# A change to a kernel

A Trainium2 kernel in Tile. Each change is traced through the code before it is run; then its result is given, and at the end why.

## The inputs

From the reference program:

~~~python
D_MODEL = 1024
BATCH = 1
SEQ = 512
DEPTH = 1
SSM_WIDTH = D_MODEL // 2
SSM_GROUP = 16
SSM_GROUPS = SSM_WIDTH // SSM_GROUP
SSM_STATE = 64
SSM_CHUNK_MAX = 512
DT_MIN = 1e-3
DT_MAX = 1e-1
ATTN_HEADS = 8
HEAD_DIM = 64
ATTN_WIDTH = ATTN_HEADS * HEAD_DIM
IDX_HEADS = 8
IDX_DIM = 64
IDX_SCALE = (IDX_HEADS * IDX_DIM) ** -0.5
TOPK_MAX = 256
Q_BLOCK = 128
RMS_EPS = 1e-6
IN_WIDTHS = (
    SSM_WIDTH,
    SSM_WIDTH,
    ATTN_WIDTH,
    HEAD_DIM,
    HEAD_DIM,
    ATTN_WIDTH,
    IDX_HEADS * IDX_DIM,
    IDX_DIM,
    IDX_HEADS,
    D_MODEL,
    D_MODEL,
)
IN_COLS = sum(IN_WIDTHS)
IN_SPLITS = tuple(int(s) for s in np.cumsum(IN_WIDTHS)[:-1])
N_HEADS = 16
HEAD_DIM_2 = D_MODEL // N_HEADS
D_ATTN = N_HEADS * HEAD_DIM_2
BLOCK_Q = 128
SB_SCALE = HEAD_DIM_2 ** -0.5
POOL_WINDOWS = (2, 4, 8, 16)
N_POOL_GROUPS = len(POOL_WINDOWS)
D_POOL = D_MODEL
POOL_GROUP_DIM = D_POOL // N_POOL_GROUPS
IN_COLS_2 = sum(SPLITS)
EPS = 1e-6
def setup_inputs(seed=0):
    out = dict(first_inputs(seed))
    for name, value in second_inputs(seed + 1).items():
        if name != "x":
            out[name + "_2"] = value
    return out
def setup_inputs(seed=0):
    import zlib
    import numpy as np
    out = dict(_drawn_inputs(seed))
    spreads = {}
    factors = {'norm_g': 8.0,
     'b_mod': 8.0,
     'a_re': 64.0,
     'a_im': 64.0,
     'b_re': 64.0,
     'b_im': 64.0,
     'c_re': 64.0,
     'c_im': 64.0,
     'log_dt': 64.0,
     'b_glu': 30.366,
     'final_g': 2.806,
     'norm_gain_2': 5.691,
     'b_ada_2': 8.0,
     'pool_scale_2': 5.416}
    for name, (base, spread) in spreads.items():
        noise = np.random.default_rng([zlib.crc32(name.encode()), seed]).standard_normal(out[name].shape)
        drawn = base * np.exp(spread * noise) if base else spread * noise
        out[name] = __import__('jax').numpy.asarray(drawn.astype(out[name].dtype))
    for name, factor in factors.items():
        out[name] = (out[name] * factor).astype(out[name].dtype)
    return out
~~~

## The kernel

This version passes the check below. Parts that the changes do not touch are left out, as marked.

~~~python
import math
from collections import deque
from contextlib import ExitStack
import numpy as np
import concourse.bacc as bacc
import concourse.bass as bass
import concourse.tile as tile
from concourse import mybir
from concourse._compat import with_exitstack
from concourse.bass_utils import run_bass_kernel_spmd
F32 = mybir.dt.float32
F32R = mybir.dt.float32r
BF = mybir.dt.bfloat16
I32 = mybir.dt.int32
AF = mybir.ActivationFunctionType
OP = mybir.AluOpType
PSUM = bass.MemoryType.PSUM
DRAM = bass.MemoryType.DRAM
D = 1024
S = 512
EPS = 1e-6
NEG = -1.0e30
# ... lines 23 to 30 left out
OFF = {0: 0, 1: 512, 3: 896, 2: 1024}
# ... lines 32 to 35 left out
NVEC = 84
# ... lines 37 to 40 left out
    def add(self):
        i = len(self.items)
        self.items.append(self.ws.add([self.w[i * 256:(i + 1) * 256, self.a:self.a + D]], 2, [None],
                                      order=False)[0][0])
        self.ws.order.append(self)
    def step(self):
        ws, V = self.ws, self.ws.nc.vector
# ... lines 48 to 62 left out
class Weights:
    LIVE = 3
    def __init__(self, nc, raws, his, los, new_acc):
        self.nc, self.raws, self.his, self.los, self.new_acc = nc, raws, his, los, new_acc
        self.items, self.raw, self.parts, self.order, self.uses = [], {}, {}, [], {}
# ... lines 68 to 70 left out
    def add(self, srcs, K, cuts, uses=1, order=True, own=None):
        i = len(self.items)
        self.items.append((srcs, K, sum(x.shape[1] for x in srcs), cuts))
        self.left.append(len(cuts))
        ids = [(i, j) for j in range(len(cuts))]
        for p in ids:
            self.uses[p] = uses
            if own:
                self.own[p] = own
        if order:
            self.order += ids
        return ids
    def load(self, upto=10 ** 9):
        while self.loaded < min(upto, len(self.items)) and self.loaded - self.used < 2:
            i = self.loaded
            srcs, K, n, _ = self.items[i]
            t = self.raws.tile([128, 2048], F32, name="raw")[:, :K * n].rearrange("p (k n) -> p k n", k=K)
# ... lines 88 to 100 left out
    def split(self, p):
        i, j = p
        ks, cs = self.items[i][3][j]
# ... lines 104 to 143 left out
class Tables:
    SETS = {AF.Exp: LOGEXP, AF.Ln: LOGEXP, AF.Silu: "silu_and_others", AF.Sin: "silu_and_others",
            AF.Sigmoid: "sigmoid_and_others", AF.Gelu_apprx_tanh: "gelu_apprx_tanh_and_others"}
    def __init__(self, tc):
        self.tc, self.set, self.load, self.phase = tc, None, None, []
    def after(self, later, earlier):
# ... lines 150 to 152 left out
    def __call__(self, out, x, func, **kw):
        s = self.SETS[func]
        if s != self.set:
            load = self.tc.nc.scalar.preload_act_table_set(s)
            for i in self.phase or ([self.load] if self.load else []):
                self.after(load, i)
            self.set, self.load, self.phase = s, load, []
        i = self.tc.nc.scalar.activation(out, x, func, **kw)
        self.after(i, self.load)
        self.phase.append(i)
# ... lines 163 to 168 left out
def tile_two_hybrid_blocks(ctx: ExitStack, tc: tile.TileContext, A: dict, out: bass.AP):
    nc = tc.nc
    TAB = Tables(tc)
    V, ACT, G, PE = nc.vector, nc.scalar, nc.gpsimd, nc.tensor
    const = ctx.enter_context(tc.tile_pool(name="const", bufs=1))
    raws = ctx.enter_context(tc.tile_pool(name="raws", bufs=2))
    his = ctx.enter_context(tc.tile_pool(name="his", bufs=3))
    los = ctx.enter_context(tc.tile_pool(name="los", bufs=3))
    qp = ctx.enter_context(tc.tile_pool(name="qp", bufs=1))
    fp = ctx.enter_context(tc.tile_pool(name="fp", bufs=4))
    sm = ctx.enter_context(tc.tile_pool(name="sm", bufs=2))
    accp = ctx.enter_context(tc.tile_pool(name="accp", bufs=1))
    dr = ctx.enter_context(tc.tile_pool(name="dr", bufs=1, space=DRAM))
    pj = ctx.enter_context(tc.tile_pool(name="pj", bufs=2, space=PSUM))
# ... lines 183 to 190 stand in the diff
    def Q2(i, dt=F32):
        return Q(i, "p (b f) -> p b f", dt, b=2)
    def f1(name="f1", dt=F32, n=S):
        return fp.tile([128, n], dt, name=name, tag="f1")
    def tps():
        return tp.tile([128, 512], F32, name="tps")
    def split(h, l, src):
        ACT.copy(h, src)
        V.tensor_sub(l, src, h.bitcast(F32))
    def bc(t, n):
        return t.unsqueeze(len(t.shape)).to_broadcast(list(t.shape) + [n])
    def run(g):
        for _ in g:
            pass
    X = [Q2(0), Q2(1)]
    for tb in range(4):
        nc.sync.dma_start(X[tb // 2][:, tb % 2], A["x"][0, tb * 128:(tb + 1) * 128])
    ident = const.tile([128, 128], F32)
    G.memset(ident, 0.0)
    G.affine_select(ident, ident, pattern=[[-1, 128]], base=0, channel_multiplier=1,
# ... lines 211 to 239 stand in the diff
            src = src[0]
        a = o // 40 and 40
        (G if a else ACT).dma_start(vrs[a][o - a:o - a + n], src[:n * 128].rearrange("(a b) -> a b", b=128))
    wm = A["w_mod"][0].rearrange("(k p) n -> p k n", p=128)
    mods = [Q(i, "p (s k n) -> p s k n", s=2, k=8) for i in (3, 4, 7, 10, 11, 12, 17, 6)]
# ... lines 245 to 251 left out
    def cuts(K, widths):
        o, r = 0, []
        for w in widths:
            r.append((slice(0, K), slice(o, o + w)))
# ... lines 256 to 264 left out
    KH = [(slice(0, 4), slice(0, 256)), (slice(4, 8), slice(0, 256))]
    def pair(a, b):
        t = {}
        def get():
            if not t:
                t[0] = [Q(i, "p (k n) -> p k n", F32R, k=8) for i in (a, b)]
# ... lines 271 to 274 left out
    cs = const.tile([128, 16], F32)
    c1, c2 = cs[:, 0:8], cs[:, 8:16]
    W = {}
    W["kw"] = ws.add([w_in[:, 2688:2760], w_in[:, 1536:1664]], 8, cuts(8, (72, 128)))
    W["qi"] = ws.add([w_in[:, 2176:2432]], 8, cuts(8, (128, 128)), own=pair(8, 9))
    W["qi"] += units(w_in, 2432, 256)
# ... lines 281 to 305 left out
    W["k2"], W["q2"], W["z2"] = [], [], []
    ZP = (0, 0, 0, 0, 0, 0, 0, 4, 4)
    for m in range(-1, 9):
        if m < 7:
            c = (m + 1) * 128
            k, q = ws.add([w_in2[:, D + c:D + c + 128], w_in2[:, c:c + 128]], 8, cuts(8, (128, 128)))
            W["k2"].append(k)
            W["q2"].append(q)
        for _ in range(ZP[m] if m >= 0 else 0):
            c = 3 * D + len(W["z2"]) * 128
            W["z2"] += ws.add([w_in2[:, c:c + 128]], 8, cuts(8, (128,)))
# ... lines 317 to 338 left out
    ws.load(2)
    load_mod(3)
    load_mod(4)
    ws.step()
    ws.step()
# ... lines 344 to 350 stand in the diff
    CW = scr[:, 1024:2048].rearrange("p (r j e n) -> p r j e n", r=2, j=4, e=2)
    vc = const.tile([128, NVEC], F32)
    for a, b in ((0, 40), (40, NVEC)):
        tv = tps()
        PE.transpose(tv[:, :b - a], vrs[a][:b - a], ident[:b - a, :b - a])
# ... lines 356 to 358 left out
    def modcols(m):
        acc = m.finish()
        ps = tps()
        for j in range(8):
            PE.matmul(ps[:, j:j + 1], acc[:, j * 128:(j + 1) * 128], ones[:, 0:1], start=True, stop=True)
        return ps[:, :8]
    def modscale(m, gain, bias, dst):
        V.tensor_add(dst, modcols(m), vc[:, bias + 8:bias + 16])
        V.scalar_tensor_tensor(dst, dst, 1.0, vc[:, gain:gain + 8], op0=OP.add, op1=OP.mult)
    def modshift(m, bias, dst):
        V.tensor_add(dst, modcols(m), vc[:, bias:bias + 8])
    def modgate(m, bias, gain, gf):
# ... lines 371 to 374 left out
        for j in range(2):
            ps = tps()
            PE.matmul(ps, ones, acc[:, j * 512:(j + 1) * 512], start=True, stop=True)
            V.tensor_add(g[:, j * 512:(j + 1) * 512], ps, g[:, j * 512:(j + 1) * 512])
    def sumsq(x, ss):
        junk = f1("junk", BF, D)[:, :x.shape[1]]
        ACT.activation(junk, x, AF.Square, accum_out=ss)
    def rsqrt(v):
        n = v.shape[1]
        r0 = sm.tile([128, n], F32, name="r0", tag=f"r0{n}")
        TAB(r0, v, AF.Ln)
        TAB(r0, r0, AF.Exp, scale=-0.5)
        t = sm.tile([128, n], F32, name="rt", tag=f"rt{n}")
        V.tensor_mul(t, r0, r0)
        V.scalar_tensor_tensor(t, t, -0.5, v, op0=OP.mult, op1=OP.mult)
        V.scalar_tensor_tensor(r0, t, 1.5, r0, op0=OP.add, op1=OP.mult)
        return r0
    def exp_exact(dst, src):
        shp = list(src.shape)
        key = "x".join(str(z) for z in shp[1:])
        nm = sm.tile(shp, F32, name="ex_t", tag="ext" + key, bufs=1)
        kk = sm.tile(shp, F32, name="ex_k", tag="exk" + key, bufs=1)
        x = sm.tile(shp, F32, name="ex_x", tag="exx" + key, bufs=1)
        V.tensor_scalar(x, src, 88.0, -88.0, op0=OP.min, op1=OP.max)
        V.tensor_scalar(nm, x, 1.0 / math.log(2.0), MAGIC + 127.0, op0=OP.mult, op1=OP.add)
        V.tensor_scalar(kk, nm, MAGIC + 127.0, None, op0=OP.subtract)
# ... lines 401 to 405 left out
        V.tensor_scalar(nm.bitcast(I32), nm.bitcast(I32), 23, None, op0=OP.logical_shift_left)
        V.scalar_tensor_tensor(dst, kk, 1.0, nm, op0=OP.add, op1=OP.mult)
    def reduce_angle(r, th, k):
        V.tensor_scalar(k, th, 1.0 / TWO_PI, MAGIC, op0=OP.mult, op1=OP.add)
        V.tensor_scalar(k, k, MAGIC, None, op0=OP.subtract)
# ... lines 411 to 419 left out
    T = {}
    A16 = dict(a=16, d=8)
    PADQ = "p (a d q) -> p a d q"
    def s5_params():
# ... lines 424 to 427 left out
        ps = tps()
# ... lines 429 to 434 left out
        def st(nm, shp=(16,)):
            return sm.tile([128] + list(shp), F32, name=nm, bufs=1)
# ... lines 437 to 444 left out
        th, tk, sn, co = st("th", (2, 16)), st("tk", (2, 16)), st("sn"), st("co")
# ... lines 446 to 489 left out
        T.update(PR=PR, PI=PI, NR=NR, bd=bd, bb=bb, th=th, mg=mg, st=st)
# ... lines 491 to 512 left out
        V.tensor_scalar(phh, phi, 384.0, None, op0=OP.add)
        V.tensor_scalar(phh, phh, 384.0, None, op0=OP.subtract)
# ... lines 515 to 520 left out
        V.tensor_tensor(x0, bc(phh, 64), cb, op=OP.mult)
        V.tensor_scalar(x1, x0, 1.0 / TWO_PI, MAGIC, op0=OP.mult, op1=OP.add)
        V.tensor_scalar(x1, x1, MAGIC, None, op0=OP.subtract)
# ... lines 524 to 526 left out
        V.tensor_tensor(x2, bc(phl, 64), cb, op=OP.mult)
# ... lines 528 to 540 left out
        T.update(E=E, coef=coef, Cr=Cr, Ci=Ci, nCi=nCi)
        yield
    def s5_bat():
        BA = T["BA"]
        BAT = [Q(4, "p (a x) -> p a x", a=16), Q(5, "p (a x) -> p a x", a=16)]
        T["BAT"] = BAT
        for r in range(2):
            for q4 in range(4):
                ps = tps()
                for j in range(4):
                    a = q4 * 4 + j
                    PE.transpose(ps[:, j * 128:(j + 1) * 128], BA[r][:, a].rearrange("p d q -> p (d q)"), ident)
                ACT.copy(BAT[r][:, q4 * 4:(q4 + 1) * 4], ps.rearrange("p (a x) -> p a x", a=4))
                yield
    def s5_w():
        Cr, Ci, PR, PI, NR = T["Cr"], T["Ci"], T["PR"], T["PI"], T["NR"]
        WR, WI = Q(6, PADQ, **A16), Q(7, PADQ, **A16)
        tq = T["tqw"]
# ... lines 559 to 564 left out
        G.tensor_tensor(WR, WR, tq, op=OP.subtract)
        outer(WI, Ci, NR)
        outer(tq, Cr, PI)
        G.tensor_tensor(WI, WI, tq, op=OP.subtract)
        T.update(WR=WR, WI=WI)
    def s5_scan(h):
        U, BAT, E, coef = T["U"], T["BAT"], T["E"], T["coef"]
        ps = big.tile([128, 1536], F32, name="big")
        sv = ps[:, :1024].rearrange("p (r a c) -> p r a c", r=2, a=8)
        a0 = 8 * h
        for a in range(8):
            for r in range(2):
                for g in range(2):
                    PE.matmul(sv[g * 64:(g + 1) * 64, r, a], BAT[r][:, a0 + a, g * 64:(g + 1) * 64],
                              U[:, 2 * (a0 + a) + g], start=True, stop=True)
        yield
        if h == 0:
            T["SP"] = Q(9, "p (r a c) -> p r a c", r=2, a=16)
            T["H"] = Q(0, "p (r a c) -> p r a c", r=2, a=16)
            G.memset(T["H"][:, :, :, 0:1], 0.0)
        SP, H = T["SP"], T["H"]
        er, ei = E[:, 0, a0:a0 + 8], E[:, 1, a0:a0 + 8]
        f2 = lambda z: z.rearrange("p a c -> p (a c)")
        for r in range(2):
            o = SP[:, r, a0:a0 + 8]
            t = f1("rot").rearrange("p (a c) -> p a c", a=8)
            V.tensor_mul(o, sv[:, r], er)
            V.tensor_mul(t, sv[:, 1 - r], ei)
            V.tensor_tensor(o, o, t, op=OP.subtract if r else OP.add)
            V.tensor_tensor_scan(f2(o), f2(coef[:, a0:a0 + 8]), f2(o), 0.0, op0=OP.mult, op1=OP.add)
            yield
        er, ei = er[:, :, :63], ei[:, :, :63]
        for r in range(2):
            o = H[:, r, a0:a0 + 8, 1:]
            t = f1("rot").rearrange("p (a c) -> p a c", a=8)[:, :, :63]
            G.tensor_tensor(o, SP[:, r, a0:a0 + 8, :63], er, op=OP.mult)
            G.tensor_tensor(t, SP[:, 1 - r, a0:a0 + 8, :63], ei, op=OP.mult)
            G.tensor_tensor(o, o, t, op=OP.add if r else OP.subtract)
# ... lines 603 to 613 stand in the diff
                a = q4 * 4 + j
                o = ps[:32, j * 128:(j + 1) * 128]
                PE.matmul(o[:, :16], bd[:, 0, a], Cr[:, a], start=True, stop=False)
                PE.matmul(o[:, :16], bd[:, 1, a], nCi[:, a], start=False, stop=True)
                PE.matmul(o[:, 16:], bd[:, 0, a], WR[:, a, :7].rearrange("p d q -> p (d q)"), start=True, stop=False)
# ... lines 619 to 624 stand in the diff
                (ACT if g else G).dma_start(KF[g][d * 16:(d + 1) * 16, :, 128 - n:],
                                            ks[g * 16:(g + 1) * 16, :, :n])
        yield
    def s5_y():
        U, KF, WR, WI, H = T["U"], T["KF"], T["WR"], T["WI"], T["H"]
        Y = Q(10, "p (g c) -> p g c", g=32)
        for b in range(2):
            ps = [tps(), tps()]
# ... lines 633 to 644 stand in the diff
            yield
        yv = yd.rearrange("(g p) (j c) -> j p g c", p=16, j=8)
        for j in range(8):
            ACT.dma_start(yv[j], Y[j * 16:(j + 1) * 16])
        yt = Q4(3)
        G.dma_start(yt, yd.rearrange("(b p) f -> p b f", p=128))
        T["yt"] = yt
        yield
    def s5_gelu():
        yt = T["yt"]
        for b in range(4):
            xr = f1("xr")
# ... lines 657 to 667 stand in the diff
                yield
        T["ya"] = (Rows([yh]), Rows([yl]))
    ss4 = sm.tile([128, 4], F32, name="ss4", bufs=1)
    for tb in range(4):
        sumsq(X[tb // 2][:, tb % 2], ss4[:, tb:tb + 1])
    V.tensor_scalar(ss4, ss4, 1.0 / D, EPS, op0=OP.mult, op1=OP.add)
    r4 = rsqrt(ss4)
    for tb in range(4):
        xt = X[tb // 2][:, tb % 2]
        if tb % 2:
            V.tensor_scalar(xt, xt, r4[:, tb:tb + 1], None, op0=OP.mult)
        else:
            ACT.mul(xt, xt, r4[:, tb:tb + 1])
    gs = const.tile([128, 8], F32)
    sh = const.tile([128, 8], F32)
    hh, hl = Rows([Q4(13, F32R), Q4(14, F32R)]), Rows([Q4(15, F32R), Q4(16, F32R)])
    warm = tps()
    for i in range(24):
        PE.matmul(warm, ntri, hw, start=True, stop=True)
    macc = Q(2, "p (f s n) -> p f s n", f=8, s=2)
    pmod = aop.tile([128, 512], F32, name="ao")
    for f in range(8):
        px = tps()
        for tb in range(4):
            PE.transpose(px[:, tb * 128:(tb + 1) * 128], X[tb // 2][:, tb % 2, f * 128:(f + 1) * 128], ident)
# ... lines 693 to 700 left out
        for i in range(2):
            PE.matmul(pm[:, i:i + 1], acc[:, i], ones[:, 0:1], start=True, stop=True)
# ... lines 703 to 706 left out
        hf = f1("hf")
        ACT.activation(hh[f], px, AF.Identity, scale=g, bias=b)
        ACT.activation(hf, px, AF.Identity, scale=g, bias=b)
        G.tensor_tensor(hl[f], hf, hh[f].bitcast(F32), op=OP.subtract)
        if f < 4:
            ws.step()
    with tc.issue_after(ws.last):
# ... lines 714 to 716 left out
        for r, nm in enumerate(("b_re", "b_im")):
            nc.sync.dma_start(bt[:, r], A[nm][0].rearrange("(a b) n p -> (b n) a p", b=2))
        for r, nm in enumerate(("c_re", "c_im")):
            for e in range(2):
                nc.sync.dma_start(CW[:, r, :, e], A[nm][0].rearrange("(j g) p n -> (g p) j n", g=8))
    def unit(p, xh, xl, post, m0=0, M=128, ps=None):
        h, l = ws.get(p)
        K = h.shape[1]
        if ps is None:
            ps = pj.tile([128, S], F32, name="pj")
        for k in range(K):
            a, b = h[:, k, m0:m0 + M], l[:, k, m0:m0 + M]
            PE.matmul(ps[:M], a, xh[k], start=k == 0, stop=False)
            PE.matmul(ps[:M], a, xl[k], start=False, stop=False)
            PE.matmul(ps[:M], b, xh[k], start=False, stop=k == K - 1)
            if k == K // 2 - 1:
                yield
        ws.done(p)
        ws.ahead()
        post(ps)
        yield
    def unit_t(parts, tb, xh, xl, post):
        ps = pj.tile([128, 256], F32, name="pj")
        t = slice(tb * 128, (tb + 1) * 128)
        for i, p in enumerate(parts):
            h, l = ws.get(p)
            for k in range(4):
                a, b = xh[4 * i + k][:, t], xl[4 * i + k][:, t]
                PE.matmul(ps, a, h[:, k], start=i == k == 0, stop=False)
                PE.matmul(ps, b, h[:, k], start=False, stop=False)
                PE.matmul(ps, a, l[:, k], start=False, stop=i == 1 and k == 3)
            ws.done(p)
        ws.ahead()
        post(ps)
        yield
# ... lines 752 to 754 left out
        def add(self, g):
            self.q.append(g)
# ... lines 757 to 766 left out
    F = Fill()
    xd = dr.tile([512, 512], F32, name="xd")
    yd = dr.tile([512, 512], F32, name="yd")
    gad = dr.tile([1024, 512], F32, name="gad")
    gbd = dr.tile([1024, 512], F32, name="gbd")
    zad = dr.tile([1024, 512], F32, name="zad")
# ... lines 773 to 788 stand in the diff
        V.tensor_copy(wiT, p2[:, :288].rearrange("p (t x) -> p t x", t=4)[:, :, 64:])
    def post_kv(ps):
        t = f1("kv")
        V.tensor_copy(t, ps)
        G.dma_start(kD[0:64], t[0:64])
        G.dma_start(kD[64:128], t[0:64])
        p2 = tps()
# ... lines 796 to 803 stand in the diff
            ACT.copy(t, ps)
            ACT.dma_start(d[i * 128:(i + 1) * 128], t)
        return post
    def post_xa(i):
        def post(ps):
            t = f1("xa")
            ACT.copy(t.rearrange("p (j c) -> p j c", j=8), ps.rearrange("p (c j) -> p j c", j=8))
            ACT.dma_start(xd[i * 128:(i + 1) * 128], t)
        return post
    def scores(qb):
        N = 128 * (qb + 1)
# ... lines 815 to 823 stand in the diff
            if h == 0:
                V.tensor_scalar(s, r[:, :N], w, None, op0=OP.mult)
            else:
                V.scalar_tensor_tensor(s, r[:, :N], w, s, op0=OP.mult, op1=OP.add)
            if h % 2:
                yield
        dg = s[:, qb * 128:]
        G.affine_select(dg, dg, pattern=[[-1, 128]], base=0, channel_multiplier=1,
                        compare_op=OP.is_ge, fill=-1.0e38)
    def topk(qb):
        N = 128 * (qb + 1)
        o = QOFF[qb]
        s = bias[:, o:o + N]
        for r in range(16):
            m8 = sm.tile([128, 8], F32, name="m8")
            V.max(m8, s)
            V.match_replace(s, m8, s, -3.0e38)
            if r % 2:
                yield
        V.tensor_scalar(s, s, -2.0e38, NEG, op0=OP.is_gt, op1=OP.mult)
    F.add(unit(W["kw"][0], hh, hl, post_kiwi, M=72))
# ... lines 845 to 852 stand in the diff
                    compare_op=OP.is_ge, fill=NEG)
    def chainit(*gs):
        for g in gs:
            yield from g
    def weave(n, *strands):
        for i in range(n):
            F.half()
            for g, first, every, steps in strands:
                if i >= first and (i - first) % every == 0:
                    for _ in range(steps):
                        next(g, None)
    def once(f):
        f()
        yield
    F.drain()
    T["tqw"] = Q(0, PADQ, **A16)
    sp5 = chainit(s5_params(), once(s5_ba), s5_e(), once(s5_w))
    for i in range(4):
        F.add(unit(W["xa"][i], hh, hl, post_xa(i)))
    weave(8, (sp5, 0, 1, 1))
    run(sp5)
    U = Q(3, "p (g c) -> p g c", g=32)
    T["U"] = U
# ... lines 876 to 878 left out
    for i in range(8):
        F.add(unit(W["ga"][i], hh, hl, spill(gad, i)))
    sg = chainit(scores(1), scores(2), scores(3))
    tk = chainit(topk(1), topk(2), topk(3))
    weave(6, (sg, 0, 1, 2), (tk, 4, 1, 1))
    run(sg)
    bat = s5_bat()
# ... lines 886 to 900 stand in the diff
    for i in range(4):
# ... lines 902 to 919 stand in the diff
                V.tensor_tensor_reduce(L[:, o:o + N], z[:, o:o + N], bias[:, o:o + N], 1.0, -3.0e38,
                                       op0=OP.add, op1=OP.max, accum_out=mx[:, qb:qb + 1])
            nm = sm.tile([128, 4], F32, name="nm")
            V.tensor_scalar(nm, mx, -0.125, None, op0=OP.mult)
            den = sm.tile([128, 4], F32, name="dn")
            for qb, o, N in blocks:
                TAB(L[:, o:o + N], L[:, o:o + N], AF.Exp, scale=0.125, bias=nm[:, qb:qb + 1],
                               accum_out=den[:, qb:qb + 1])
            state[h] = (L, den)
        def norm(h):
            L, den = state[h]
            rc = sm.tile([128, 4], F32, name="rc")
            V.reciprocal(rc, den)
            for qb, o, N in blocks:
                V.tensor_scalar(L[:, o:o + N], L[:, o:o + N], rc[:, qb:qb + 1], None, op0=OP.mult)
        def tr(h):
            L, _ = state.pop(h)
            pt = Q((9, 7, 8, 4)[h % 4])
            PT[h % 2] = pt
            for kbs, o, n in (((0,), 0, 512), ((1, 3), 512, 512), ((2,), 1024, 256)):
                ps = tps()
                for kb in kbs:
                    for qb in range(kb, 4):
                        c = OFF[kb] + (qb - kb) * 128 - o
                        PE.transpose(ps[:, c:c + 128], L[:, QOFF[qb] + kb * 128:QOFF[qb] + kb * 128 + 128], ident)
                if kbs == (0,):
                    ACT.copy(pt[:, o:o + n], ps[:, :n])
                else:
                    V.tensor_copy(pt[:, o:o + n], ps[:, :n])
        def av(h):
            ao = aop.tile([128, 512], F32, name="ao")
            for kb in range(4):
                for e in range(2):
                    PE.matmul(ao[e * 64:(e + 1) * 64, kb * 128:], vT[:, kb],
                              PT[e][:, OFF[kb]:OFF[kb] + 512 - 128 * kb], start=kb == 0, stop=kb == 3)
            V.tensor_mul(zb[:, h // 2], ao, zb[:, h // 2])
        for h in range(9):
            if h < 8:
                logits(h)
            yield
# ... lines 960 to 963 left out
            yield
# ... lines 965 to 971 left out
    for i in range(8):
        F.add(unit(W["gb"][i], hh, hl, spill(gbd, i)))
    gg = None
    gs2 = const.tile([128, 8], F32)
    sh2 = const.tile([128, 8], F32)
    modscale(W["scale2"], 40, 48, gs2)
    for i in range(16):
# ... lines 979 to 983 left out
        if i == 4:
            gg = s5_gelu()
            next(gg)
        elif i in (6, 8):
            next(gg)
# ... lines 989 to 995 stand in the diff
            t = ysg[i] = f1("sg")
            TAB(t, ps, AF.Sigmoid, bias=vc[:, 68 + i:69 + i])
        return post
    def glu_a(i):
        def post(ps):
            t = ysg.pop(i)
            V.scalar_tensor_tensor(t, ps, vc[:, 64 + i:65 + i], t, op0=OP.add, op1=OP.mult)
            V.tensor_mul(t, t, za[:, i])
            split(ph[:, i], pl[:, i], t)
        return post
    for i in range(4):
        p = W["glu"][i]
        F.add(unit(p, yh, yl, glu_b(i), 128))
        F.add(unit(p, yh, yl, glu_a(i), 0))
# ... lines 1010 to 1013 left out
    run(hg)
    bh, bl = Q4(14, F32R), Q4(4, F32R)
    for i in range(4):
        split(bh[:, i], bl[:, i], zb[:, i])
    GA, GB = Rows([Q4(8), Q4(9)]), Rows([Q4(6), Q4(7)])
# ... lines 1019 to 1025 stand in the diff
    mh, ml = Rows([Q4(15, F32R), Q4(16, F32R)]), Rows([Q4(10, F32R), Q4(11, F32R)])
    def post_b(i):
        def post(ps):
            TAB(GB[i], GB[i], AF.Sigmoid)
            V.tensor_mul(GB[i], ps, GB[i])
        return post
    def post_a(i):
        def post(ps):
            TAB(GA[i], GA[i], AF.Sigmoid)
            V.tensor_mul(GA[i], ps, GA[i])
            V.tensor_add(GA[i], GA[i], GB[i])
            split(mh[i], ml[i], GA[i])
        return post
    for i in range(8):
        pa, pb = W["ab"][i // 2]
        m0 = (i % 2) * 128
        F.add(unit(pb, bh, bl, post_b(i), m0))
# ... lines 1043 to 1049 stand in the diff
            t = f1("rs", n=256)
            V.tensor_mul(t, ps, GF[:, s])
            x = X[tb // 2][:, tb % 2, s]
            V.tensor_add(x, t, x)
        return post
    H2h, H2l = Rows([Q4(13, F32R), Q4(14, F32R)]), Rows([Q4(3, F32R), Q4(4, F32R)])
    XG = Q2(17)
    A_B = (slice(0, 768), slice(768, D))
    def normed(x, xg, gain):
        ss = sm.tile([128, 2, 2], F32, name="ss", tag="ss")
        for i, s in enumerate(A_B):
# ... lines 1061 to 1063 left out
            if i == 0:
                yield
        v = sm.tile([128, 2], F32, name="v")
# ... lines 1067 to 1071 left out
    def chain(tb):
        y, xg = X[tb // 2][:, tb % 2], XG[:, tb % 2]
        r = yield from normed(y, xg, GF[:, D:])
# ... lines 1075 to 1077 left out
        yield
        t = slice(tb * 128, (tb + 1) * 128)
        for j in range(2):
            ps = tps()
            for f in range(4):
                PE.transpose(ps[:, f * 128:(f + 1) * 128], y[:, (j * 4 + f) * 128:(j * 4 + f + 1) * 128], ident)
            hf = f1("hf").rearrange("p (b f) -> p b f", b=4)
            for f in range(4):
                c = j * 4 + f
                ACT.activation(H2h[c][:, t], ps[:, f * 128:(f + 1) * 128], AF.Identity,
# ... lines 1088 to 1090 left out
            G.tensor_tensor(H2l.t[j][:, :, t], hf, H2h.t[j][:, :, t].bitcast(F32), op=OP.subtract)
        yield
    for c in range(2):
        for tb in range(4):
            F.add(unit_t(W["out"][c], tb, mh, ml, residual(c, tb)))
            if c == 0 and tb == 0:
                modgate(W["gate"], A["b_mod"][0], A["final_g"], GF)
# ... lines 1098 to 1100 left out
    def post_v(c, tb):
        return lambda ps: ACT.copy(V2[tb // 2][:, tb % 2, c * 256:(c + 1) * 256], ps)
# ... lines 1103 to 1109 left out
    V2 = [Q2(6), Q2(7)]
    for tb in range(4):
        if tb == 1:
            next(cg[3])
        for c in (0, 1):
            F.add(unit_t(W["v2"][c], tb, H2h, H2l, post_v(c, tb)))
        F.drain()
    for c in (2, 3):
        for tb in range(4):
# ... lines 1119 to 1163 stand in the diff
                          V2[kb // 2][:, kb % 2, m * 128 + e * 64:m * 128 + (e + 1) * 64],
# ... lines 1165 to 1173 stand in the diff
            V.tensor_copy(t, ps)
            G.dma_start(d[i * 128:(i + 1) * 128], t)
# ... lines 1176 to 1182 stand in the diff
    for m in range(9):
        if m < 7:
            kqunits(m + 1)
        for i in range(ZP[m]):
            i = next(zi)
            F.add(unit(W["z2"][i], H2h, H2l, spill_v(zad, i)))
        n, done = len(F.q) * 2, 0
        for i in range(6):
# ... lines 1191 to 1195 left out
            if i % 3 == 2 and 1 <= h <= 16:
                stick_w(h - 1)
            t = min(n, n * (i + 1) // 5)
            F.half(t - done)
            done = t
# ... lines 1201 to 1206 stand in the diff
    for g in range(4):
        V.tensor_scalar(adj[:, g], adj[:, g], float(2 << g), None, op0=OP.min)
    V.reciprocal(adj, adj)
    for g in range(4):
        V.tensor_scalar(adj[:, g], adj[:, g], float(2 << g), None, op0=OP.mult)
    up = Q(16)
# ... lines 1213 to 1215 left out
    dd = Q4(2, F32R)
    PAH, PAL = Rows([Q4(10, F32R), Q4(11, F32R)]), Rows([Q4(12, F32R), Q4(5, F32R)])
    PBH, PBL = Rows([Q4(6, F32R), Q4(7, F32R)]), Rows([Q4(17, F32R), Q4(15, F32R)])
# ... lines 1219 to 1223 left out
    def post_u(g, e):
        def post(ps):
            u = uu[0]
            ACT.copy(u[:, 16:], ps)
            cur = u
            for lv in range(g + 1):
                nx = uu[1 + lv % 2]
                d = 1 << lv
                G.tensor_tensor(nx[:, 16:], cur[:, 16:], cur[:, 16 - d:16 + S - d], op=OP.add)
                cur = nx
            V.tensor_mul(cur[:, 16:32], cur[:, 16:32], adj[:, g])
            V.scalar_tensor_tensor(cur[:, 16:], cur[:, 16:], 1.0 / (2 << g), u[:, 16:], op0=OP.mult, op1=OP.subtract)
            split(dd[:, e], dd[:, 2 + e], cur[:, 16:])
        return post
    def post_zp(i):
        def post(ps):
            z = zs[i] = f1("zs")
            TAB(z, ps, AF.Silu)
        return post
    def post_pool(i):
        def post(ps):
            z = zs.pop(i)
            V.scalar_tensor_tensor(z, ps, vc[:, 76 + i:77 + i], z, op0=OP.mult, op1=OP.mult)
            split(PBH[i], PBL[i], z)
        return post
    for g in range(4):
        for e in range(2):
            F.add(unit(W["u"][2 * g + e], H2h, H2l, post_u(g, e)))
        for e in range(2):
            F.add(unit(W["zp"][2 * g + e], H2h, H2l, post_zp(2 * g + e)))
        for e in range(2):
            F.add(unit(W["pool"][g], Rows([dd[:, 0:2]]), Rows([dd[:, 2:4]]), post_pool(2 * g + e), e * 128))
# ... lines 1256 to 1260 left out
    M = Rows([Q4(8), Q4(9)])
    SG = Q4(16)
    GF = Q(2)
    X = [Q2(0), Q2(1)]
# ... lines 1265 to 1270 left out
    def br_b(i, e):
        def post(ps):
            V.tensor_mul(SG[:, 2 + e], ps, SG[:, 2 + e])
            V.tensor_add(M[i], M[i], SG[:, 2 + e])
# ... lines 1275 to 1336 left out
~~~

## The check

Each version is built for the chip and then run in the instruction-level simulator with its race detector on. The run must end, and the outputs must be finite and agree with the reference within bounds. A version can fail by a data race, a semaphore race, a deadlock, NaN or inf, wrong values, a read of memory that it has not written, or a refusal by the build. The simulator fills memory that was never written with NaN and refuses most reads of bytes that still belong to an earlier tile. Tile gives a tile its slot at its first write; tiles of one tag take their slots in the order in which the code first writes them, while other ready work may be reordered; a deadlock over slots is found when the kernel is built.

## Change 1, to the kernel above

~~~diff
--- before.py
+++ after.py
@@ -183,8 +183,15 @@
     tp = ctx.enter_context(tc.tile_pool(name="tp", bufs=2, space=PSUM))
     big = ctx.enter_context(tc.tile_pool(name="big", bufs=1, space=PSUM))
     aop = ctx.enter_context(tc.tile_pool(name="aop", bufs=1, space=PSUM))
+    SHORT = (0, 1, 2, 5, 10, 11, 12, 15, 16, 17)
+    phase = ctx.enter_context(ExitStack())
+    cur = {}
+    def new_phase():
+        phase.close()
+        cur["q"] = phase.enter_context(tc.tile_pool(name="qs", bufs=1, reuse_waits="tile"))
+    new_phase()
     def Q(i, shape=None, dt=F32, **kw):
-        t = qp.tile([128, 2048], dt, name=f"q{i}", tag=f"q{i}")
+        t = (cur["q"] if i in SHORT else qp).tile([128, 2048], dt, name=f"q{i}", tag=f"q{i}")
         return t if shape is None else t.rearrange(shape, **kw)
     def Q4(i, dt=F32):
         return Q(i, "p (b f) -> p b f", dt, b=4)
@@ -211,29 +218,22 @@
                     compare_op=OP.not_equal, fill=1.0)
     ones = const.tile([128, 128], F32)
     G.memset(ones, 1.0)
-    trif = sm.tile([128, 128], F32, name="mod0", bufs=1)
+    trif = f1("trif", n=128)
     G.memset(trif, -1.0)
     G.affine_select(trif, trif, pattern=[[-1, 128]], base=0, channel_multiplier=1,
                     compare_op=OP.is_ge, fill=0.0)
-    mk = sm.tile([128, 128], F32, name="mod1", bufs=1)
-    G.memset(mk, 0.0)
-    G.affine_select(mk, mk, pattern=[[1, 128]], base=0, channel_multiplier=-1,
-                    compare_op=OP.is_gt, fill=NEG)
     cidx = const.tile([128, 64], F32)
     G.iota(cidx, pattern=[[1, 64]], base=0, channel_multiplier=0, allow_small_or_imprecise_dtypes=True)
     adj = const.tile([128, 4, 16], F32, name="adj")
     G.iota(adj, pattern=[[0, 4], [1, 16]], base=1, channel_multiplier=0, allow_small_or_imprecise_dtypes=True)
-    identb = const.tile([128, 128], BF)
-    V.tensor_copy(identb, ident)
     nones = const.tile([128, 128], F32R)
     V.tensor_scalar(nones, ones, -1.0, None, op0=OP.mult)
     ntri = const.tile([128, 128], F32R)
     V.tensor_copy(ntri, trif)
-    maskb = const.tile([128, 128], BF)
-    V.tensor_copy(maskb, mk)
     hw = f1("hw", F32R)
     V.tensor_scalar(hw.rearrange("p (a b) -> p a b", a=4), ones.unsqueeze(1).to_broadcast([128, 4, 128]), 1.0, None, op0=OP.mult)
-    vrs = {0: const.tile([40, 128], F32, name="vr0"), 40: const.tile([NVEC - 40, 128], F32, name="vr1")}
+    scr = Q(5)
+    vrs = {0: scr[:40, 1024:1152], 40: scr[:NVEC - 40, 1152:1280]}
     for name, o, n in VECS:
         src = A[name]
         while len(src.shape) > 1:
@@ -344,7 +344,6 @@
     with tc.issue_after(ws.last):
         for f in range(5, 8):
             load_mod(f)
-    scr = Q(5)
     prow = scr[:16, 0:384].rearrange("p (a b) -> p a b", a=3)
     ldt = scr[:16, 384:386]
     bt = scr[:, 512:1024].rearrange("p (r a q) -> p r a q", r=2, a=16)
@@ -603,11 +602,7 @@
         yield
     def s5_k():
         WR, WI, Cr, nCi, bd = T["WR"], T["WI"], T["Cr"], T["nCi"], T["bd"]
-        KF = [Q(8, "p (a x) -> p a x", a=16), Q(9, "p (a x) -> p a x", a=16)]
-        T["KF"] = KF
         ks = Q(11)[:32].rearrange("p (a x) -> p a x", a=16)
-        G.memset(KF[0], 0.0)
-        G.memset(KF[1], 0.0)
         for q4 in range(4):
             ps = tps()
             for j in range(4):
@@ -619,6 +614,10 @@
                 PE.matmul(o[:, 16:], bd[:, 1, a], WI[:, a, :7].rearrange("p d q -> p (d q)"), start=False, stop=True)
             ACT.copy(ks[:, q4 * 4:(q4 + 1) * 4], ps[:32].rearrange("p (a x) -> p a x", a=4))
             yield
+        KF = [Q(8, "p (a x) -> p a x", a=16), Q(9, "p (a x) -> p a x", a=16)]
+        T["KF"] = KF
+        G.memset(KF[0], 0.0)
+        G.memset(KF[1], 0.0)
         for d in range(8):
             n = (d + 1) * 16
             for g in range(2):
@@ -633,12 +632,16 @@
             for j in range(16):
                 PE.matmul(ps[j % 2][:, j // 2 * 64:j // 2 * 64 + 64], KF[j % 2][:, b * 8 + j // 2],
                           U[:, b * 16 + j], start=j < 2, stop=False)
+                if j % 8 == 7:
+                    yield
             for j in range(16):
                 p = slice((j % 2) * 64, (j % 2) * 64 + 64)
                 a = b * 8 + j // 2
                 o = ps[j % 2][:, j // 2 * 64:j // 2 * 64 + 64]
                 PE.matmul(o, WR[p, a].rearrange("p d q -> p (d q)"), H[p, 0, a], start=False, stop=False)
                 PE.matmul(o, WI[p, a].rearrange("p d q -> p (d q)"), H[p, 1, a], start=False, stop=j >= 14)
+                if j % 4 == 3:
+                    yield
             for e in range(2):
                 ACT.copy(Y.rearrange("p (b j e) c -> p b e j c", b=2, e=2)[:, b, e],
                          ps[e].rearrange("p (g c) -> p g c", g=8))
@@ -657,11 +660,11 @@
             G.dma_start(xr, xd[b * 128:(b + 1) * 128])
             V.scalar_tensor_tensor(yt[:, b], xr, vc[:, 72 + b:73 + b], yt[:, b], op0=OP.mult, op1=OP.add)
         ya = Q4(0)
-        yh, yl = Q4(10, F32R), Q4(2, F32R)
         for b in range(4):
             TAB(ya[:, b].rearrange("p (c j) -> p j c", j=8),
                            yt[:, b].rearrange("p (j c) -> p j c", j=8), AF.Gelu_apprx_tanh)
         yield
+        yh, yl = Q4(10, F32R), Q4(3, F32R)
         for b in range(4):
             split(yh[:, b], yl[:, b], ya[:, b])
             if b % 2:
@@ -773,16 +776,19 @@
     x2d = dr.tile([512, 1024], F32, name="x2d")
     BK = Q(17)
     bias = BK[:, :1280]
-    kiD = BK[:, 1280:1792]
-    kD = const.tile([128, S], F32, name="kD")
+    kD = BK[:, 1280:1792]
+    kiH = const.tile([128, S], F32R, name="kiH")
+    kiL = const.tile([128, S], F32R, name="kiL")
     wiT = const.tile([128, 4, 8], F32, name="wiT")
     vT = const.tile([128, 4, 64], F32, name="vT")
-    qi = Q4(4)
+    qi = [Q4(4, F32R), Q4(9, F32R)]
+    HALF = (slice(0, 64), slice(64, 128))
     def post_kiwi(ps):
         t = f1("kw")
         V.tensor_copy(t[:72], ps[:72])
-        G.dma_start(kiD[0:64], t[0:64])
-        G.dma_start(kiD[64:128], t[0:64])
+        for e, p in enumerate(HALF):
+            V.tensor_copy(kiH[p], t[:64])
+            G.tensor_tensor(kiL[p], t[:64], kiH[HALF[0]].bitcast(F32), op=OP.subtract)
         p2 = tps()
         for tb in range(4):
             PE.transpose(p2[:, tb * 72:(tb + 1) * 72], t[:72, tb * 128:(tb + 1) * 128], ident[:72, :72])
@@ -796,8 +802,15 @@
         for tb in range(4):
             PE.transpose(p2[:, tb * 128:(tb + 1) * 128], t[:, tb * 128:(tb + 1) * 128], ident)
         V.tensor_copy(vT, p2.rearrange("p (t x) -> p t x", t=4)[:, :, 64:])
-    def to(dst):
-        return lambda ps: ACT.copy(dst, ps)
+    def pairs(q, i, s=1.0):
+        def post(ps):
+            for e, p in enumerate(HALF):
+                h, l = q[e][p], q[e][HALF[1 - e]]
+                if i is not None:
+                    h, l = h[:, i], l[:, i]
+                ACT.mul(h, ps[p], s)
+                V.scalar_tensor_tensor(l, ps[p], s, h.bitcast(F32), op0=OP.mult, op1=OP.subtract)
+        return post
     def spill(d, i):
         def post(ps):
             t = f1("sp")
@@ -815,9 +828,11 @@
         o = QOFF[qb]
         s = bias[:, o:o + N]
         for h in range(8):
-            p = slice((h % 2) * 64, (h % 2) * 64 + 64)
+            p = HALF[h % 2]
             ps = tps()
-            PE.matmul(ps[:, :N], qi[p, h // 2, qb * 128:(qb + 1) * 128], kiD[p, :N], start=True, stop=True)
+            q = qi[h % 2][:, h // 2, qb * 128:(qb + 1) * 128]
+            PE.matmul(ps[:, :N], q, kiH[:, :N], start=True, stop=False)
+            PE.matmul(ps[:, :N], q[p], kiL[p, :N], start=False, stop=True)
             r = f1("relu")
             ACT.activation(r[:, :N], ps[:, :N], AF.Relu, scale=512.0 ** -0.5)
             w = wiT[:, qb, h:h + 1]
@@ -845,8 +860,11 @@
     F.add(unit(W["kw"][1], hh, hl, post_kv))
     b3 = big.tile([128, 1536], F32, name="big")
     b4 = [b3[:, i * 512:(i + 1) * 512] for i in range(3)] + [None]
+    def post_qi(ps):
+        pairs(qi, 0)(b4[0])
+        pairs(qi, 1)(ps)
     for i in range(4):
-        F.add(unit(W["qi"][i], hh, hl, to(qi[:, i]), ps=b4[i]))
+        F.add(unit(W["qi"][i], hh, hl, (lambda ps: None, post_qi, pairs(qi, 2), pairs(qi, 3))[i], ps=b4[i]))
     b0 = bias[:, QOFF[0]:QOFF[0] + 128]
     G.memset(b0, 0.0)
     G.affine_select(b0, b0, pattern=[[-1, 128]], base=0, channel_multiplier=1,
@@ -886,15 +904,15 @@
     weave(4, (bat, 0, 1, 2), (tk, 0, 1, 2))
     run(bat)
     scan = chainit(s5_scan(0), s5_scan(1))
-    weave(6, (tk, 0, 1, 2), (scan, 0, 1, 1))
-    qF = Q4(12)
+    kg = s5_k()
+    weave(6, (tk, 0, 1, 2), (scan, 0, 1, 1), (kg, 2, 1, 1))
+    qF = [Q4(12, F32R), Q4(2, F32R)]
     za, zb = Q4(5), Q4(1)
     def silu(dst):
         return lambda ps: TAB(dst, ps, AF.Silu)
     for i in range(4):
-        F.add(unit(W["q"][i], hh, hl, to(qF[:, i])))
-    kg = s5_k()
-    weave(8, (tk, 0, 1, 1), (scan, 0, 1, 1), (kg, 3, 1, 1))
+        F.add(unit(W["q"][i], hh, hl, pairs(qF, i)))
+    weave(8, (tk, 0, 1, 1), (scan, 0, 1, 1))
     run(scan)
     run(kg)
     yg = s5_y()
@@ -902,18 +920,23 @@
         F.add(unit(W["za"][i], hh, hl, silu(za[:, i])))
     for i in range(4):
         F.add(unit(W["zb"][i], hh, hl, silu(zb[:, i])))
-    weave(8, (tk, 0, 1, 1), (yg, 2, 2, 1))
+    weave(8, (tk, 0, 1, 1), (yg, 1, 1, 2))
     run(tk)
     run(yg)
     def heads():
         PT = [None, None]
         blocks = [(qb, QOFF[qb], 128 * (qb + 1)) for qb in (3, 2, 0, 1)]
         state = {}
+        kH, kL = kiH, kiL
+        ACT.copy(kH, kD)
+        V.tensor_sub(kL, kD, kH.bitcast(F32))
         def logits(h):
-            p = slice((h % 2) * 64, (h % 2) * 64 + 64)
+            p = HALF[h % 2]
             z = big.tile([128, 1536], F32, name="big")
             for qb, o, N in blocks:
-                PE.matmul(z[:, o:o + N], qF[p, h // 2, qb * 128:(qb + 1) * 128], kD[p, :N], start=True, stop=True)
+                q = qF[h % 2][:, h // 2, qb * 128:(qb + 1) * 128]
+                PE.matmul(z[:, o:o + N], q, kH[:, :N], start=True, stop=False)
+                PE.matmul(z[:, o:o + N], q[p], kL[p, :N], start=False, stop=True)
             L = Q(6 if h % 2 else 11)[:, :1280]
             mx = sm.tile([128, 4], F32, name="mx")
             for qb, o, N in blocks:
@@ -989,7 +1012,7 @@
         elif i == 10:
             run(gg)
     yh, yl = T["ya"]
-    ph, pl = Q4(3, F32R), Q4(13, F32R)
+    ph, pl = Q4(0, F32R), Q4(13, F32R)
     ysg = {}
     def glu_b(i):
         def post(ps):
@@ -1019,7 +1042,7 @@
     for t, d in ((GA, gad), (GB, gbd)):
         for j in range(2):
             G.dma_start(t.t[j], d[j * 512:(j + 1) * 512].rearrange("(b p) f -> p b f", p=128))
-    X = [Q2(0), Q2(1)]
+    X = [Q2(2), Q2(1)]
     for tb in range(4):
         G.dma_start(X[tb // 2][:, tb % 2], A["x"][0, tb * 128:(tb + 1) * 128])
     ph, pl, bh, bl = Rows([ph]), Rows([pl]), Rows([bh]), Rows([bl])
@@ -1043,7 +1066,7 @@
         F.add(unit(pa, ph, pl, post_a(i), m0))
     for i in range(32):
         F.half()
-    GF = Q(2)
+    GF = Q(0)
     def residual(c, tb):
         def post(ps):
             s = slice(c * 256, (c + 1) * 256)
@@ -1119,45 +1142,65 @@
             F.add(unit_t(W["v2"][c], tb, H2h, H2l, post_v(c, tb)))
     F.drain()
     AO = Rows([Q4(8), Q4(9)])
-    wb = [Q(i) for i in (0, 1, 5, 17)]
-    spb = [Q(i)[:, :1280] for i in (10, 16)]
-    hb = [Q(i, dt=F32R)[:, :1280] for i in (11, 12)]
-    lb = [Q(i, dt=F32R)[:, :1280] for i in (2, 15)]
-    kq = [(wb[2 * i][:, 1280:1792], wb[2 * i + 1][:, 1280:1792]) for i in range(2)]
+    new_phase()
+    def stick_tiles(name, n, cols, dt=F32):
+        return [cur["q"].tile([128, cols], dt, name=f"{name}{i}") for i in range(n)]
+    wb, spb = stick_tiles("wb", 4, 1280), stick_tiles("sp", 2, 1280)
+    hb, lb = stick_tiles("hb", 2, 1280, F32R), stick_tiles("lb", 2, 1280, F32R)
+    slb = stick_tiles("sl", 2, 640, F32R)
+    kq = [stick_tiles(f"kq{i}_", 5, 512, F32R) for i in range(2)]
     def stick_z(h):
-        p = slice((h % 2) * 64, (h % 2) * 64 + 64)
-        ks, qs = kq[h // 2 % 2]
+        k, q, kl = kq[h // 2 % 2][h % 2], kq[h // 2 % 2][2 + h % 2], kq[h // 2 % 2][4]
+        p = HALF[h % 2]
         z = big.tile([128, 1536], F32, name="big")
         for kb in (0, 1, 3, 2):
             o, N = OFF[kb], 512 - 128 * kb
-            PE.matmul(z[:, o:o + N], ks[p, kb * 128:(kb + 1) * 128], qs[p, kb * 128:], start=kb != 3, stop=False)
-            PE.matmul(z[:, o:o + 128], identb, maskb, start=False, stop=kb != 1)
-        w, sp = wb[h % 4][:, :1280], spb[h % 2]
+            c = slice(kb * 128, (kb + 1) * 128)
+            PE.matmul(z[:, o:o + N], k[:, c], q[:, kb * 128:], start=kb != 3, stop=False)
+            PE.matmul(z[:, o:o + N], kl[p, c], q[p, kb * 128:], start=False, stop=kb != 1)
+        w, sp = wb[h % 4], spb[h % 2]
         ACT.copy(w, z[:, :1280])
+        dg = w.rearrange("p (a b) -> p a b", b=128)
+        for d, a in ((dg[:, 0:9:4], [[0, 3]]), (dg[:, 7], [])):
+            G.affine_select(d, d, pattern=a + [[1, 128]], base=0, channel_multiplier=-1,
+                            compare_op=OP.is_gt, fill=NEG)
         V.tensor_scalar(sp, w, 40.0, None, op0=OP.min)
         TAB(sp, sp, AF.Exp)
     def stick_sp(h):
-        w, sp = wb[h % 4][:, :1280], spb[h % 2]
+        w, sp = wb[h % 4], spb[h % 2]
+        hi, lo = hb[h % 2], lb[h % 2]
         TAB(sp, sp, AF.Ln, bias=1.0)
         V.tensor_max(sp, sp, w)
-        ACT.copy(hb[h % 2], sp)
-        V.tensor_sub(lb[h % 2], sp, hb[h % 2].bitcast(F32))
+        ACT.copy(hi, sp)
+        V.tensor_sub(lo, sp, hi.bitcast(F32))
+        sl = slb[h % 2]
+        f = lo.bitcast(F32)
+        G.tensor_scalar(sl[:, 384:512], f[:, 1024:1152], 1.0, None, op0=OP.mult)
+        G.tensor_tensor(sl[:, 512:640], f[:, 1152:1280], f[:, 896:1024], op=OP.add)
+        G.tensor_scalar(sl[:, 0:128], f[:, 512:640], 1.0, None, op0=OP.mult)
+        G.tensor_tensor(sl[:, 128:384], f[:, 640:896], sl[:, 384:640].bitcast(F32), op=OP.add)
     def stick_w(h):
-        w = wb[h % 4][:, :1280]
-        z = big.tile([128, 1536], F32, name="big")
+        w = wb[h % 4]
+        z0, z1 = tps(), tps()
+        z2 = aop.tile([128, 512], F32, name="ao")
+        hi, lo = hb[h % 2], lb[h % 2]
+        sl = slb[h % 2]
+        after = {0: sl[:, 0:384], 1: sl[:, 384:640], 2: lo[:, 896:1024]}
         for kb in (0, 1, 3, 2):
             o, N = OFF[kb], 512 - 128 * kb
-            for x, last in ((hb[h % 2], False), (lb[h % 2], True)):
-                PE.matmul(z[:, o:o + N], ntri, x[:, o:o + N], start=kb != 3 and not last,
-                          stop=last and kb == 3)
-                for k2 in range(kb + 1, 4):
-                    o2, N2 = OFF[k2], 512 - 128 * k2
-                    PE.matmul(z[:, o + (k2 - kb) * 128:o + N], nones, x[:, o2:o2 + N2], start=False,
-                              stop=last and k2 == 3 and kb != 1)
-        V.tensor_add(w, z[:, :1280], w)
+            z = {0: z0, 1: z1, 2: z2[:, :256], 3: z1[:, 384:]}[kb]
+            PE.matmul(z[:, :N], ntri, hi[:, o:o + N], start=kb != 3, stop=False)
+            PE.matmul(z[:, :N], ntri, lo[:, o:o + N], start=False, stop=kb == 3)
+            for k2 in range(kb + 1, 4):
+                o2, N2 = OFF[k2], 512 - 128 * k2
+                PE.matmul(z[:, (k2 - kb) * 128:N], nones, hi[:, o2:o2 + N2], start=False, stop=False)
+            if kb < 3:
+                PE.matmul(z[:, 128:N], nones, after[kb], start=False, stop=kb != 1)
+        for o, z in ((0, z0), (512, z1), (1024, z2[:, :256])):
+            V.tensor_add(w[:, o:o + z.shape[1]], z, w[:, o:o + z.shape[1]])
         TAB(w, w, AF.Exp)
     def stick_av(m):
-        ao = aop.tile([128, 512], F32, name="ao")
+        ao = pj.tile([128, 512], F32, name="pj")
         for kb in range(4):
             for e in range(2):
                 PE.matmul(ao[e * 64:(e + 1) * 64, kb * 128:],
@@ -1165,9 +1208,13 @@
                           wb[(2 * m + e) % 4][:, OFF[kb]:OFF[kb] + 512 - 128 * kb], start=kb == 0, stop=kb == 3)
         V.tensor_copy(AO[m], ao)
     def post_k(m):
-        return lambda ps: ACT.copy(kq[m % 2][0], ps)
-    def post_q(m):
-        return lambda ps: ACT.mul(kq[m % 2][1], ps, 0.125)
+        def post(ps):
+            t = kq[m % 2]
+            for e, p in enumerate(HALF):
+                ACT.copy(t[e][p], ps[p])
+                V.tensor_sub(t[4][p], ps[p], t[e][p].bitcast(F32))
+                V.tensor_copy(t[e][HALF[1 - e]], t[e][p].bitcast(F32))
+        return post
     def spill_v(d, i):
         def post(ps):
             t = f1("sp")
@@ -1176,7 +1223,7 @@
         return post
     def kqunits(m):
         F.add(unit(W["k2"][m], H2h, H2l, post_k(m)))
-        F.add(unit(W["q2"][m], H2h, H2l, post_q(m)))
+        F.add(unit(W["q2"][m], H2h, H2l, pairs(kq[m % 2][2:4], None, 0.125)))
     kqunits(0)
     F.drain()
     zi = iter(range(8))
@@ -1201,6 +1248,7 @@
             if i == 5 and m > 0:
                 stick_av(m - 1)
     F.drain()
+    new_phase()
     ZA = Rows([Q4(0), Q4(1)])
     for j in range(2):
         G.dma_start(ZA.t[j], zad[j * 512:(j + 1) * 512].rearrange("(b p) f -> p b f", p=128))
~~~

### Trace

1. The hunks in order.
 - `Q` sends tags 0, 1, 2, 5, 10, 11, 12, 15, 16, 17 to a closable pool `qs`.
 - `trif` moves to tag `f1`; `mk`, `identb`, `maskb` go; `vrs` become slices of `scr = Q(5)`.
 - `s5_k` creates and clears KF after its matmuls. `s5_y` yields more often. `yl` goes to Q3.
 - `kD` moves into BK; `kiH`/`kiL` replace `kiD`; `qi` uses Q4 and Q9; `pairs` stores high/low halves; `scores` uses two matmuls.
 - `post_qi` delays unit 0's evacuation. `kg` is woven earlier. `qF` uses Q12 and Q2.
 - `heads` reuses `kiH`/`kiL` for k. `ph` goes to Q0, X to Q2 and Q1, GF to Q0.
 - The stick phase gets its own tiles, an `affine_select` mask, `sl` sums, and PSUM from `tp`, `aop` and `pj`. `new_phase()` is called again at its end.

2. Pool phases. Does any tile of `qs` cross a close? The first close comes after `F.drain()` and `AO`. Live then are H2h/H2l (13, 14, 3, 4), V2 (6, 7) and AO (8, 9), all in `qp`. The old code overwrote 0, 1, 5, 17, 10, 16, 11, 12, 2, 15 at this point, which is exactly SHORT, so they were dead. The second close follows a drain and `stick_av(7)` (m=8); afterwards ZA, `up`, `dd` and the rest are new tiles. Bytes per partition: SHORT is 10·8192 = 81920; stick is 4·5120 + 2·5120·3 + 2·2560 + 10·2048 = 76800. It fits. `post_u` assigns `cur` locally, so the dictionary survives.

3. `scr` slices. `vrs` lie in columns 1024:1280, rows 0..39 and 0..43; CW later covers 1024:2048. The transposes into `vc` are written before the CW loads, so the WAR is on one tile and tracked. Q5 is not among `mods` (3, 4, 7, 10, 11, 12, 17, 6). `trif` in `f1` is read only by the `ntri` copy, and `hw` only by the warm matmuls; neither waits for a later `f1` tile. Closed.

4. Q9. `W["qi"]` units 0 and 1 own weights in `pair(8, 9)`, with Q9 holding one part. Does a write of `qi[1]` wait for weights still needed? Unit 0's post does nothing; its result stays in `b4[0]`, bank 0 of `big`. `post_qi` runs after unit 1's last matmul and `ws.done`, then writes both columns. Unit 1 lands in `b4[1]`, unit 2 in `b4[2]`, so bank 0 is intact. The next Q9 tile is SP, in `s5_scan(0)` after `run(sg)`; then KF[1].

5. `kg` order. `s5_scan` yields 1+2+1 = 4 times per half. In `weave(6)` the scan strand uses trips 0..3 for half 0, trip 4 for half 1's matmuls, trip 5 for r=0. `kg` runs on trips 2..5: four q4 yields, none touching KF. `weave(8)` finishes the scan; `run(kg)` then first writes Q8 and Q9, after the last SP read. `ks` (Q11) and `qF[1]` (Q2) are now written earlier. Their previous owners are left out; should a later scan read still use one, the slot write waits, and no such read depends on `ks` or `qF`. `big` and `tp` are separate, so no cycle shows.

6. `pairs` and scores. For e=0, partitions 0..63 get the high part and 64..127 the low; for e=1 reversed. `V.scalar_tensor_tensor(l, ps[p], s, h...)` has one PSUM and one SBUF input at the same start, legal by the Trainium skill's one-PSUM-input rule. `q·kiH` over 128 rows gives qh·kh + ql·kh; `q[p]·kiL[p]` adds qh·kl. `kiL[64:128]` subtracts `kiH[0:64]`, already written. Both GpSimd inputs are in SBUF and start at partition 0.

7. `heads`. `ACT.copy(kH, kD)` overwrites `kiH` after `run(sg)`. `kD`, columns 1280:1792 of BK, does not meet `bias[:, :1280]`. In `logits` each block finishes both matmuls before the next `start=True` in its bank, so cleared bits harm nothing, as the Trainium skill's PSUM page describes clearing.

8. Later moves. `yl` in Q3 is first written after all four Gelu reads of `yt`. `ph` in Q0 follows `ya`, already split. X in Q2 follows `qF[1]`, after `run(hg)`. GF in Q0 is written after the 32 halves that consume `ph`.

9. `stick_z`. Blocks of w: diagonals at columns 0, 512, 1024, 896 are blocks 0, 4, 8, 7; `dg[:, 0:9:4]` and `dg[:, 7]` name them. The condition column − partition > 0 equals the old `mk`. For kb=3, `start=False` follows kb=1's start in bank 1, whose bits at 384..511 are clear, so it overwrites and then adds.

10. `stick_w`. `sl[384:512]` is kb2/q2; `[512:640]` is kb2/q3 + kb3/q3; `[0:128]` is kb1/q1; `[128:384]` is kb1/q2,q3 + the previous sums. Widths: kb=0 takes 384 into z0[128:512], kb=1 takes 256 into z1[128:384], kb=2 takes 128 into z2[128:256]. All match. kb=3 writes z1[384:] after kb=1's start. The adds cover 512+512+256 = 1280.

11. PSUM slots. z0 and z1 take both `tp` slots; nothing else in the loop takes `tp`. `stick_av` moves to `pj`, with two slots: a half-done unit holds one and av the other, and each completes on its own. `s5_y` holds both `tp` slots across yields; the woven za/zb units use `pj` and `topk` uses no PSUM. No cycle.

12. kq. `post_k` writes both halves of t[0], t[1] and t[4]; `pairs` fills t[2], t[3]. `stick_z` reads indices h%2, 2+h%2 and 4: all written, under the same m parity.

13. Weighing. No printed line yields a wrong index, unwritten read or slot cycle. The riskiest new access is `qi[1]` in Q9 over live weights, closed by `post_qi` running after unit 1. What remains is the unseen `reuse_waits="tile"` behaviour and the left-out Q owners. The forecast is a pass.

Verdict before the run: it passes the check (chance of passing: 75 in 100).

### Result

The version passed the check.

## Why change 1 passed

A near version deadlocked:

~~~text
DeadlockException: Deadlock detected!
Tile q9_448 (needed by I-556, InstActivation from kernel.py::802) is waiting for a slot of tag 'q9' (without tag= or offset=, a tile's tag is its name) of pool 'qp' (bufs=1); all of that tag's slots are held by q9_256.
Tile q8_896 (needed by I-897, InstTensorTensor from kernel.py::513) is waiting for a slot of tag 'q8' (without tag= or offset=, a tile's tag is its name) of pool 'qp' (bufs=1); all of that tag's slots are held by q8_255.
[cut]
~~~

From that version to this one (the hunks that bear on the fault; 14 others are left out):

~~~diff
--- before.py
+++ after.py
@@ -852,6 +861,9 @@
     b3 = big.tile([128, 1536], F32, name="big")
     b4 = [b3[:, i * 512:(i + 1) * 512] for i in range(3)] + [None]
+    def post_qi(ps):
+        pairs(qi, 0)(b4[0])
+        pairs(qi, 1)(ps)
     for i in range(4):
-        F.add(unit(W["qi"][i], hh, hl, pairs(qi, i), ps=b4[i]))
+        F.add(unit(W["qi"][i], hh, hl, (lambda ps: None, post_qi, pairs(qi, 2), pairs(qi, 3))[i], ps=b4[i]))
     b0 = bias[:, QOFF[0]:QOFF[0] + 128]
     G.memset(b0, 0.0)
~~~

The weak point is `qi = [Q4(4, F32R), Q4(9, F32R)]`. Tag `q9` has one slot, and `W["qi"]` has `own=pair(8, 9)`, whose `get` creates `Q(8)` and `Q(9)` for the weights of units 0 and 1. Any write of `qi[1]` must therefore follow unit 1's last weight read.

This version does that with `lambda ps: None` for unit 0, whose result stays in `b4[0]`. `post_qi`, run as unit 1's post after its matmuls, evacuates columns 0 and 1 together. Unit 1 writes `b4[1]`, a different bank of `b3`.

The near version used `pairs(qi, i)` for every unit, so in code order unit 0's `ACT.mul` is the first write of `qi[1]`, ahead of unit 1's reads of its weights. The message shows it: `q9_448`, needed by activation I-556, waits for `q9_256`. That holder and `q8_255` fit the two tiles made in sequence by `get`. `q8_896`, waiting on `q8_255`, looks like the same stuck pair. The message is cut, so the edge that kept unit 1 from running ahead is not named.

The message shows the single slot still held, and the check's text says that a tile takes its slot at its first write; neither states that the slot is freed only after its tile's last reader, but the message fits that rule. In the kernel before the change `qi` lay in `Q4(4)` alone, which avoided the conflict. The near version was stopped while it was being built, so its fault involves no chip.

The trace in hindsight. The forecast was right. Step 4 decided it: it asked whether writing `qi[1]` waits for weights still needed and closed it with `post_qi` running after unit 1's last matmul, which is the repair the near version lacks.

The byte totals (81920 and 76800), the four scan yields per half and the block numbers 0, 4, 8, 7 recount correctly.

Step 4's "with Q9 holding one part" rested on left-out lines of `split`. Step 13 on `reuse_waits="tile"`, step 5 on the left-out owners, and step 11 on left-out lines of the loop were also unconfirmed. The pass, build and simulator run together, settles those doubts for this build: no slot cycle and no unwritten read appeared. Chip behaviour was not run.

To carry over. When a change puts a result into a single-slot tag that staged weights also own, find the last unit reading those weights and check that the result's first write, in code order, comes after it.
